# A change to a kernel

A Trainium2 kernel in raw Bass. Each change is traced through the code before it is run; then its result is given, and at the end why.

## The inputs

From the reference program:

~~~python
D_MODEL = 2048
BATCH = 1
SEQ = 256
DEPTH = 1
CHUNK = 64
D_MIX = D_MODEL
D_LRU = D_MIX // 2
D_POOL = D_MIX - D_LRU
LRU_HEADS = 16
LRU_HEAD_DIM = D_LRU // LRU_HEADS
CONV_WIDTH = 4
LRU_C = 8.0
POOL_WINDOWS = (2, 4, 8, 16)
POOL_GROUPS = len(POOL_WINDOWS)
POOL_GROUP_DIM = D_POOL // POOL_GROUPS
D_FF = ((8 * D_MODEL + 3 * 256 - 1) // (3 * 256)) * 256
N_MOD = 6
EPS = 1e-6
RET_HEADS = 4
RET_HEAD_DIM = 256
RET_WIDTH = RET_HEADS * RET_HEAD_DIM
RET_CHUNK = 128
RET_ROPE_THETA = 10000.0
MOBA_HEADS = 8
MOBA_HEAD_DIM = 128
MOBA_WIDTH = MOBA_HEADS * MOBA_HEAD_DIM
MOBA_BLOCK = 256
MOBA_TOPK = 3
MOBA_Q_CHUNK = 64
ROPE_THETA = 500000.0
ROT_DIM = MOBA_HEAD_DIM // 4
D_FF_2 = 5632
CONV_WIDTH_2 = 3
IN_SIZES = (RET_WIDTH, RET_WIDTH, RET_WIDTH, RET_WIDTH,
            MOBA_WIDTH, MOBA_WIDTH, MOBA_WIDTH,
            D_MODEL, D_MODEL)
IN_TOTAL = sum(IN_SIZES)
_drawn_inputs = setup_inputs
def setup_inputs(seed=0):
    out = dict(first_inputs(seed))
    for name, value in second_inputs(seed + 1).items():
        if name != "x":
            out[name + "_2"] = value
    return out
def setup_inputs(seed=0):
    import zlib
    import numpy as np
    out = dict(_drawn_inputs(seed))
    spreads = {}
    factors = {'g_norm_mix': 3.073,
     'b_conv': 3.804,
     'b_rg_a': 8.0,
     'b_rg_i': 8.0,
     'g_norm_ffn': 3.075,
     'ret_norm_w_2': 3.356,
     'conv_b_2': 8.0}
    for name, (base, spread) in spreads.items():
        noise = np.random.default_rng([zlib.crc32(name.encode()), seed]).standard_normal(out[name].shape)
        drawn = base * np.exp(spread * noise) if base else spread * noise
        out[name] = __import__('jax').numpy.asarray(drawn.astype(out[name].dtype))
    for name, factor in factors.items():
        out[name] = (out[name] * factor).astype(out[name].dtype)
    return out
~~~

## The kernel

This version passes the check below. Parts that the changes do not touch are left out, as marked.

~~~python
from contextlib import ExitStack
import concourse.bass as bass
import concourse.mybir as mybir
import numpy as np
F32 = mybir.dt.float32
F32R = mybir.dt.float32r
ACT = mybir.ActivationFunctionType
ALU = mybir.AluOpType
AX = mybir.AxisListType
P = 128
T = 256
D = 2048
DB = D // P
SLAB = 256
CHUNKS = 4
KT = DB // CHUNKS
RAW = 8
RING = 4
EPS = 1e-6
# ... lines 20 to 27 left out
N_MOD = 6
FFN_GROUPS = (8, 8, 6)
RET_HEADS, RET_DIM, RET_THETA = 4, 256, 10000.0
MOBA_HEADS, MOBA_DIM, MOBA_THETA = 8, 128, 500000.0
ROT = MOBA_DIM // 4
# ... lines 33 to 35 left out
OUT_SLABS = D // SLAB
# ... lines 37 to 44 left out
EARLY_RING = 4
LATE_RING = 2
HALF_SLABS = 8
# ... lines 48 to 55 left out
    at = list(range(HALF_CHUNKS))
# ... lines 57 to 89 left out
def build(nc, dram, out):
    ctx = ExitStack()
    def at(name, shape, offset, dt=F32):
        return nc.alloc_sbuf_tensor_at(name, shape, dt, offset=offset)
# ... lines 94 to 99 left out
    split = at("split", [P, RING, KT, 2, SLAB], place(RING * KT * 2 * SLAB * 4), F32R)
    H_AT = place(DB * 2 * T * 4)
    h_s = at("h_s", [P, DB, 2, T], H_AT, F32R)
    MID = place(DB * 2 * T * 4)
    x_t = at("x_t", [P, DB, T], place(DB * T * 4))
    low = at("low", [P, 2, 2, T], place(2 * 2 * T * 4))
    val_at = place(2 * 2 * T * 4)
    val = at("val", [P, 2, 2, T], val_at)
    val4 = at("val4", [P, 4, T], val_at)
    par = at("par", [P, N_PARAMS], place(N_PARAMS * 4))
    mod = at("mod", [P, N_MOD * DB], place(N_MOD * DB * 4))
    ident = at("ident", [P, P], place(P * 4))
    ones = at("ones", [P, P], place(P * 4))
# ... lines 113 to 121 left out
    inv_n = at("inv_n", [P, 16], place(64))
    s_max = at("s_max", [P, 2], place(32))
    s_neg = at("s_neg", [P, 2], place(32))
    s_sum = at("s_sum", [P, 2], place(32))
    s_inv = at("s_inv", [P, 2], place(32))
    SSQ = place(2048)
    ssq = at("ssq", [P, 2, T], SSQ)
    RSTD = place(1024)
    rstd = at("rstd", [P, T], RSTD)
    diag = at("diag", [P, 2, P], RSTD)
    F = place(0)
    mid_s = at("mid_s", [P, DB, 2, T], MID, F32R)
# ... lines 134 to 177 left out
    out_t = at("out_t", [P, DB, T], MID)
    assert F + 49504 <= nc.sbuf_usable_end, (F + 49504, nc.sbuf_usable_end)
    def col(name, k=0, n=1):
        a = PARAMS[name][0] + k
        return par[:, a:a + n]
    ps = ctx.enter_context(nc.psum_tensor("ps", [P, 2, 2, 512], F32))
    pm = [ctx.enter_context(nc.psum_tensor(f"pm{k}", [P, 512], F32)) for k in range(4)]
    def ada_slot(slot):
        return ride[:, slot, :, :] if slot < LATE_RING else ride_2[:, slot - LATE_RING, :, :]
    def ada_place(piece):
# ... lines 188 to 190 left out
        slot, turn = (piece - first_late) % LATE_RING, (piece - first_late) // LATE_RING
        before = first_late // EARLY_RING
        last = piece - LATE_RING if turn else first_late - EARLY_RING + slot
# ... lines 194 to 204 left out
    def sem(name):
        return ctx.enter_context(nc.semaphore(name))
    raw_loaded = [sem(f"raw_loaded{k}") for k in range(RAW)]
    hi_ready = sem("hi_ready")
    lo_ready = sem("lo_ready")
    chunk_used = sem("chunk_used")
    low_copied = sem("low_copied")
    evacuated = sem("evacuated")
# ... lines 213 to 217 left out
    constants = sem("constants")
    ada_loaded = [sem(f"ada_loaded{k}") for k in range(EARLY_RING)]
    c_ready = sem("c_ready")
    rows_ready = sem("rows_ready")
    add_loaded = [sem(f"add_loaded{k}") for k in range(OUT_ADD_RING)]
# ... lines 223 to 228 stand in the diff
    mod_ready = sem("mod_ready")
    squared = sem("squared")
    x_updated = sem("x_updated")
    ssq_added = sem("ssq_added")
    gf_squared = sem("gf_squared")
# ... lines 234 to 236 left out
    ssq_summed = sem("ssq_summed")
    var_ready = sem("var_ready")
    std_ready = sem("std_ready")
# ... lines 240 to 282 left out
    ret_hi = sem("ret_hi")
    ret_ready = sem("ret_ready")
    merged_t = sem("merged_t")
    merged_hi = sem("merged_hi")
    merged_ready = sem("merged_ready")
# ... lines 288 to 293 stand in the diff
    FFN_SPAN = sum(2 * n + OUT_SLABS for n in FFN_GROUPS)
    S_IN2 = S_FFN + FFN_SPAN
    S_MERGE = S_IN2 + IN2_SLABS
    S_OUT2 = S_MERGE + OUT_SLABS
    S_FFN2 = S_OUT2 + OUT_SLABS
    S_END = S_FFN2 + FFN_SPAN
    def groups(first):
        S, pairs = first, 0
# ... lines 302 to 306 left out
        for first in (S_FFN, S_FFN2):
# ... lines 308 to 313 left out
    def _(sp):
        sp.dma_start(par[:, :], dram["params"]).then_inc(params_loaded, 16)
        def load(pair, c, src, kt=KT):
            if not (isinstance(pair, int) and pair == 0):
                sp.wait_ge(lo_ready, 2 * CHUNKS * pair + c - RAW + 1)
            sp.dma_start(raw[:, c, 0:kt, :].rearrange("p k n -> p (k n)"), src).then_inc(raw_loaded[c], 16)
        def chunk(w, slab, c):
            return w[bass.ds(slab, 1), c].rearrange("a p n -> p (a n)")
        sp.dma_start(x_t[:, :, :], dram["x_fm"].rearrange("(b p) t -> p b t", p=P)).then_inc(x_loaded, 16)
        def load_ada(slot, n, i):
            part = ADA_ORDER[n]
            src = dram["w_ada"][2 * i * P:2 * i * P + 2 * P, part * ADA_COLS:(part + 1) * ADA_COLS]
            sp.dma_start(ada_slot(slot), src.rearrange("(k p) n -> p k n", p=P)).then_inc(ada_loaded[slot], 16)
        for piece in range(EARLY * PIECES):
            if piece >= EARLY_RING:
                sp.wait_ge(ada_multiplied, piece - EARLY_RING + 1)
            load_ada(piece % EARLY_RING, piece // PIECES, piece % PIECES)
        for G in range(RAW):
            slab, c = _early(G)
            load(0, G, dram["w_in"][slab, c])
        done_pairs = -(-(RIDE_SLABS * CHUNKS + RAW) // (2 * CHUNKS))
        for G in range(RAW, done_pairs * 2 * CHUNKS):
            for r, at in enumerate(RIDE_AT):
                if at == G - RAW:
                    piece = EARLY * PIECES + r
                    slot, _, free = ada_place(piece)
                    sp.wait_ge(ada_multiplied, free)
                    load_ada(slot, piece // PIECES, piece % PIECES)
            for j, at in enumerate(ADD_AT):
                if at == G - RAW:
                    where, slot, _ = add_slot(j)
                    if j == 0:
                        sp.wait_ge(chunk_used, CHUNKS * S_OUT)
                    elif j == OUT_ADDS:
                        sp.wait_ge(ada_multiplied, TENSOR_PARTS * PIECES)
                    if OUT_ADD_RING <= j < OUT_ADDS:
                        sp.wait_ge(ada_added, j - OUT_ADD_RING + 1)
                    elif j >= OUT_ADDS + FFN_ADD_RING:
                        sp.wait_ge(ada_added, j - FFN_ADD_RING + 1)
# ... lines 353 to 355 left out
                    sp.dma_start(where, src).then_inc(add_loaded[slot], 16)
            if G < 2 * HALF_CHUNKS:
                slab, c = _early(G)
                load(G // (2 * CHUNKS), G % (2 * CHUNKS), dram["w_in"][slab, c])
                continue
            S, c = G // CHUNKS, G % CHUNKS
# ... lines 362 to 385 left out
        with sp.Fori(0, OUT_SLABS // 2) as i:
            for c in range(2 * CHUNKS):
                w = (dram["w_ret_up_2"], dram["w_moba_up_2"])[c // 2 % 2]
                load(i + S_MERGE // 2, c, chunk(w, i * 2 + c // CHUNKS, c % 2))
        with sp.Fori(0, OUT_SLABS // 2) as i:
# ... lines 391 to 401 stand in the diff
        pool.memset(rg_a[:, :, :], 0.0).then_inc(constants, 1)
        pool.memset(rg_i[:, :, :], 0.0).then_inc(constants, 1)
        pool.memset(xr_pad[:, :, 0:PAD], 0.0).then_inc(constants, 1)
        pool.memset(pool_x[:, :, :, 0:WPAD], 0.0).then_inc(constants, 1)
        pool.memset(pool_a[:, :, 0:WPAD], 0.0).then_inc(constants, 1)
        for n in range(16):
            pool.memset(inv_n[:, n:n + 1], 1.0 / (n + 1)).then_inc(constants, 1)
        pool.dma_start(ident[:, :], dram["ident"]).then_inc(ident_loaded, 16)
# ... lines 410 to 415 left out
        pool.wait_ge(chunk_used, CHUNKS * S_FFN)
# ... lines 417 to 422 left out
    def _(pe):
        def slab(S, s, acts, kt=KT, guard=None, tok=False, rides=False, after=None):
            if not (isinstance(S, int) and S < 2):
                pe.wait_ge(evacuated, evac_count_of(S) - 1)
            for c in range(CHUNKS):
                if guard is not None:
                    guard(c)
                multiply(CHUNKS * S + c, c, s, acts, c * kt, kt, c == 0, c == CHUNKS - 1, tok)
                if rides:
                    ride_along(CHUNKS * S + c)
                if after is not None:
                    after(c)
        def multiply(G, slot, s, acts, k0, kt, first, last, tok=False, ready=None):
            pe.wait_ge(lo_ready, G + 1)
            for k in range(kt):
# ... lines 438 to 447 left out
                for b in range(2):
                    if tok:
                        mm = pe.matmul(ps[:, s, b, 0:SLAB], acts[:, k0 + k, 1, b * P:(b + 1) * P],
                                       split[:, slot, k, 0, :], start=False, stop=stop)
                    else:
                        mm = pe.matmul(ps[:, s, b, 0:T], split[:, slot, k, 1, b * P:(b + 1) * P],
                                       acts[:, k0 + k, 0, :], start=False, stop=stop)
            mm.then_inc(chunk_used, 1)
        offset = [HALF_SLABS]
        def evac_count_of(S):
            return S + offset[0]
        def multiply_ada(piece):
# ... lines 460 to 465 left out
            for e in range(2):
                k = 2 * i + e
                for h in range(2):
                    g = 32 * (2 * h + e)
                    mm = pe.matmul(pm[2 + n % 2][g:g + 1, :], c_act[:, k:k + 1], src[:, e, 512 * h:512 * h + 512],
                                   start=(i == 0), stop=(i == PIECES - 1))
            mm.then_inc(ada_multiplied, 1)
        def turn_ada(n):
            pe.wait_ge(row_copied, n + 1)
            for j in range(4):
                mm = pe.matmul(pm[2 + n % 2][:, 2 * j:2 * j + 2], row[:, j * P:(j + 1) * P], sel[:, :],
                               start=True, stop=True)
            mm.then_inc(ada_turned, 1)
        def turn_sums(n):
# ... lines 480 to 482 left out
            for j in range(8):
                block = sums[:, j * P:(j + 1) * P] if ADA_ORDER[n] < ADA_FIRST else \
                    sums.rearrange("q (p j) -> q j p", j=8)[:, j, :]
                mm = pe.matmul(pm[2 + n % 2][:, j:j + 1], block, ones[:, 0:1], start=True, stop=True)
            mm.then_inc(ada_turned, 1)
        def ride_along(G):
            for r, at in enumerate(RIDE_AT):
                if at == G:
                    multiply_ada(EARLY * PIECES + r)
            for n, at in LAST_RIDE.items():
                if at + 2 == G and n != 3:
                    turn_ada(n)
            for n, at in LAST_ADD.items():
# ... lines 496 to 508 stand in the diff
                    sum_squares(n)
                pe.wait_ge(h_ready, DB * k + KT * (c + 1))
            return guard
        pe.wait_ge(constants, 1)
# ... lines 513 to 520 left out
        def gates(q):
# ... lines 522 to 526 left out
            for b in range(2):
                blk = 2 * q + b
                pe.matmul(pm[b][:, 0:T], rg_a[:, blk, :], xc[:, blk, :], start=True, stop=True)
                mm = pe.matmul(pm[b][:, T:2 * T], rg_i[:, blk, :], xc[:, blk, :], start=True, stop=True)
            mm.then_inc(gates_mm, 1)
        def pool_product(g):
# ... lines 533 to 537 left out
            for b in range(2):
                for k in range(2):
                    mm = pe.matmul(pm[0][:, b * T:(b + 1) * T], w_pool[:, g, k, b * P:(b + 1) * P],
                                   pool_x[:, g, k, WPAD:], start=(k == 0), stop=(k == 1))
            mm.then_inc(pool_mm, 1)
        def half_slab(E, after=None):
            if E >= 2:
                pe.wait_ge(evacuated, E - 1)
            for c in range(2):
                k0 = KT * (2 * (E // HALF_SLABS) + c)
                if E % HALF_SLABS == 0:
                    pe.wait_ge(h_ready, k0 + KT)
                multiply(2 * E + c, (2 * E + c) % RING, E % 2, h_s, k0, KT, c == 0, c == 1)
                ride_along(2 * E + c)
        for E in range(HALF_SLABS):
            half_slab(E)
        turn_ada(3)
        for q in range(IN_SLABS):
            if q < HALF_SLABS:
                half_slab(HALF_SLABS + q)
            else:
                slab(S_IN + q, q % 2, h_s, rides=True)
            if 1 <= q <= 4:
                gates(q - 1)
            if q == 6:
                pool_product(0)
            if 8 <= q <= 10:
# ... lines 565 to 581 stand in the diff
                if c == 0:
                    pe.wait_ge(evacuated, evac_count_of(gu + s) - 1)
                multiply(G, G % RING, s, h_s, c * KT, KT, c == 0, c == CHUNKS - 1,
                         ready=DB + c * KT if s == 0 else None)
        def ffn(first, k_h, n_sq, h_s, mid_s, n_in=None):
            for g, gu, n, down, kt, pairs in groups(first):
                done = 0
                if g == 0:
# ... lines 590 to 592 left out
                    for i in range(first == S_FFN, done):
                        for s in range(2):
                            slab(gu + 2 * i + s, s, h_s, guard=normed(k_h, n_in) if i + s == 0 else None,
                                 rides=first == S_FFN)
                with pe.Fori(done, n) as i:
                    slab(i * 2 + gu, 0, h_s)
                    slab(i * 2 + gu + 1, 1, h_s)
                def hidden(c):
# ... lines 601 to 611 stand in the diff
            if j == 0:
                pe.wait_ge(tables_loaded, 16 * 5)
            if j >= 1:
                pe.wait_ge(rotated, j)
            pe.matmul(pm[0][0:ROT, :], perm[:, :], qk_m[0:ROT, 2 * (j % 4):2 * (j % 4) + 2, j // 4, :],
# ... lines 617 to 624 left out
        def moba_turn(h):
# ... lines 626 to 629 left out
            for j in range(3):
                mm = pe.transpose(pm[2][:, j * P:(j + 1) * P], prob[:, h % 2, j * P:(j + 1) * P], ident[:, :])
            mm.then_inc(turned, 1)
# ... lines 633 to 640 left out
        def ret_score(h):
# ... lines 642 to 646 left out
            for k in range(2):
                mm = pe.matmul(pm[0][:, T:3 * P], qk_r[:, h, 1, k, P:T], qk_r[:, h, 0, k, P:T],
                               start=(k == 0), stop=(k == 1))
            mm.then_inc(ret_scores, 1)
        def ret_out(h):
# ... lines 652 to 655 left out
            for e in range(2):
                c0 = h * RET_DIM + e * P
                pe.matmul(pm[1][:, e * T:(e + 1) * T], v_r[:, 0, c0:c0 + P], prob[:, h % 2, 0:T], start=True, stop=False)
                mm = pe.matmul(pm[1][:, e * T + P:(e + 1) * T], v_r[:, 1, c0:c0 + P], prob[:, h % 2, T:3 * P],
                               start=False, stop=True)
            mm.then_inc(ret_mm, 1)
        def ret_sum(h):
# ... lines 663 to 666 left out
            pe.matmul(pm[2][:, 0:T], ones[:, :], val[:, 0, 1, :], start=False, stop=True).then_inc(ret_summed, 1)
        for q in range(IN2_SLABS):
# ... lines 669 to 672 left out
            if q == 2:
                pe.wait_ge(rstd_ready, 1)
                pe.wait_ge(ident_loaded, 16)
                for b in range(2):
                    mm = pe.matmul(pm[3][:, b:b + 1], rstd_h[:, b * P:(b + 1) * P], ident[:, 0:1], start=True, stop=True)
                mm.then_inc(rstd_turned, 1)
# ... lines 679 to 692 left out
        with pe.Fori(0, OUT_SLABS) as m:
            for s, acts in ((0, o_r), (1, o_m)):
                pe.wait_ge(evacuated, m * 2 + HALF_SLABS + S_MERGE + s - 1)
                for c in range(2):
                    multiply(m * CHUNKS + CHUNKS * S_MERGE + 2 * s + c, 2 * s + c, s, acts, c * KT, KT, c == 0, c == 1)
        offset[0] = HALF_SLABS + OUT_SLABS
# ... lines 699 to 705 left out
        ffn(S_FFN2, 3, 4, mid_s, h_s, n_in=3)
    @block.scalar
    def _(act):
        def convert(pair, s, c, kt=KT):
            G = 2 * CHUNKS * pair + CHUNKS * s + c
            act.wait_ge(raw_loaded[CHUNKS * s + c], 16 * (pair + 1))
            if not (isinstance(pair, int) and G < RING):
                act.wait_ge(chunk_used, G - RING + 1)
            act.activation(split[:, c, 0:kt, 0, :], raw[:, CHUNKS * s + c, 0:kt, :], ACT.Copy).then_inc(hi_ready, 1)
        def copy_low(E, s, used):
            act.wait_ge(chunk_used, used)
            if not (isinstance(E, int) and E < 2):
# ... lines 718 to 724 stand in the diff
                else:
                    convert(pair + 1, 0, c, kt_next)
# ... lines 727 to 736 stand in the diff
                act.wait_ge(ada_turned, n)
            act.activation(row[:, :], pm[2 + n % 2][:, :], ACT.Copy).then_inc(row_copied, 1)
        def copy_rides(G):
            for n, at in LAST_RIDE.items():
                if at + 1 == G and n != 3:
                    copy_row(n)
        def square(n, j, pre=None):
            act.wait_ge(x_updated, OUT_SLABS * (n - 1) + j + 1)
            if pre is not None:
                k_h, dst, gains = pre
                for b in range(2 * j, 2 * j + 2):
                    act.activation(dst[:, b, 0, :], x_t[:, b, :], ACT.Copy, scale=gains[:, b:b + 1]).then_inc(norm_hi, 1)
                if k_h == 2:
                    for b in range(2):
                        sq = act.activation(sq_gf[:, j % 2, b, :], x_t[:, 2 * j + b, :], ACT.Square,
                                            scale=col("g_norm_final", 2 * j + b))
                    sq.then_inc(gf_squared, 1)
            act.activation(val[:, j % 2, :, :], x_t[:, 2 * j:2 * j + 2, :], ACT.Square).then_inc(squared, 1)
        def root(n):
            act.wait_ge(var_ready, n + 1)
# ... lines 757 to 769 stand in the diff
        act.activation(c_act[:, :], col("c", 0, DB), ACT.Silu).then_inc(c_ready, 1)
        act.wait_ge(x_loaded, 16)
        for j in range(OUT_SLABS):
            if j >= 2:
                act.wait_ge(ssq_added, j - 1)
            act.activation(val[:, j % 2, :, :], x_t[:, 2 * j:2 * j + 2, :], ACT.Square).then_inc(squared, 1)
# ... lines 776 to 785 left out
        def half_turn(E, mid=None):
            for c in range(2):
                G = 2 * E + c
# ... lines 789 to 796 left out
        for E in range(HALF_SLABS):
# ... lines 798 to 801 left out
        def sigmoids(q):
            act.wait_ge(gates_mm, q + 1)
            for b in range(2):
                blk = 2 * q + b
                act.activation(gate_r[:, blk, :], pm[b][:, 0:T], ACT.Sigmoid, bias=col("b_rg_a", blk))
                last = act.activation(gate_i[:, blk, :], pm[b][:, T:2 * T], ACT.Sigmoid, bias=col("b_rg_i", blk))
            last.then_inc(gates_read, 1)
        def lru_decay(half):
# ... lines 810 to 815 left out
            for blk in range(4 * half, 4 * half + 4):
                last = act.activation(gate_r[:, blk, :], gate_r[:, blk, :], ACT.Exp, scale=lam_8[:, blk:blk + 1])
            last.then_inc(decays, 1)
# ... lines 819 to 838 left out
        def gelu(j):
            act.wait_ge(evacuated, HALF_SLABS + 8 + j + 1)
            act.activation(val[:, j % 2, :, :], val[:, j % 2, :, :], ACT.Gelu_apprx_tanh).then_inc(gelu_ready, 1)
        def y_high(j):
            act.wait_ge(y_full, j + 1)
            act.activation(mid_s[:, LB + 2 * j:LB + 2 * j + 2, 0, :], xc[:, 2 * j:2 * j + 2, :], ACT.Copy).then_inc(y_hi, 1)
        def pool_high(g):
# ... lines 846 to 848 left out
            for b in range(2):
                ins = act.activation(mid_s[:, 2 * g + b, 0, :], pm[0][:, b * T:(b + 1) * T], ACT.Copy,
                                     scale=col("ls_pool", 2 * g + b))
            ins.then_inc(pool_hi, 1)
        for q in range(IN_SLABS):
            if q < HALF_SLABS:
                half_turn(HALF_SLABS + q, first_mid(q))
            else:
                turn(q // 2, q % 2, mid=first_mid(q))
        gelu(3)
        y_high(3)
        act.activation(s_inv[:, :], inv_n[:, 0:2], ACT.Sqrt)
        for q in range(OUT_SLABS):
            def mid(c):
# ... lines 863 to 871 stand in the diff
                    pair = i + gu // 2
                    def up_mid(c):
                        if c == 0 and first == S_FFN:
                            act.wait_ge(evacuated, pair * 2 + (HALF_SLABS + 1))
# ... lines 876 to 884 left out
                if first == S_FFN and g == 0:
# ... lines 886 to 891 left out
                    act.wait_ge(evacuated, gu + HALF_SLABS + 1)
# ... lines 893 to 896 left out
                elif g == 0:
                    done = 1
                    hidden_pair(0, mid=lambda slab, c: root(3) if (slab, c) == (0, 2) else None)
                with act.Fori(done, n - 1) as i:
# ... lines 901 to 906 stand in the diff
                        turn(i + down // 2, 1)
                else:
                    for q in range(OUT_SLABS):
                        def mid(c):
                            if c == 0 and q >= 1:
                                square(n_sq, q - 1, pre)
                        if q < OUT_SLABS - 1:
                            turn((down + q) // 2, q % 2, mid, kt_next=kt)
                        elif down + q + 1 < S_END:
# ... lines 916 to 923 stand in the diff
            act.activation(prob[:, h % 2, 0:P], prob[:, h % 2, 0:P], ACT.Exp, bias=s_neg[:, 0:1], scale=MOBA_DIM ** -0.5,
                           accum_out=s_sum[:, 0:1])
            act.activation(prob[:, h % 2, P:3 * P], prob[:, h % 2, P:3 * P], ACT.Exp, bias=s_neg[:, 1:2], scale=MOBA_DIM ** -0.5,
                           accum_out=s_sum[:, 1:2]).then_inc(exped, 1)
# ... lines 928 to 935 left out
        def ret_square(h):
            act.wait_ge(ret_mm, h + 1)
            act.wait_ge(act_done, FB // 2 + min(2 * h + 1, 4) + max(2 * h - 3, 0))
            act.activation(val[:, 0, :, :].rearrange("p b t -> p (b t)"), pm[1][:, :], ACT.Square).then_inc(ret_squared, 1)
        def ret_root(h):
            act.wait_ge(ret_var, h + 1)
            act.activation(rstd[:, :], rstd[:, :], ACT.Sqrt).then_inc(ret_std, 1)
# ... lines 943 to 962 left out
        for q in range(IN2_SLABS):
# ... lines 964 to 968 left out
            if q >= 28:
                k = q - 28
                sg, j = (sig_r, k) if k < 8 else (sig_m, k - 8)
                act.wait_ge(evacuated, HALF_SLABS + S_IN2 + q + 1)
                act.activation(sg[:, 2 * j:2 * j + 2, :], val[:, q % 2, :, :], ACT.Sigmoid).then_inc(act_done, 1)
        for m in range(OUT_SLABS):
            pair, s = (S_MERGE + m) // 2, m % 2
# ... lines 976 to 982 left out
            copy_low(HALF_SLABS + S_MERGE + 2 * m + 1, 1, CHUNKS * (S_MERGE + m) + 4)
            act.wait_ge(merged_t, m + 1)
            act.activation(h_s[:, 2 * m:2 * m + 2, 0, :], val[:, 0, :, :], ACT.Copy).then_inc(merged_hi, 1)
        offset[0] = HALF_SLABS + OUT_SLABS
        pre_2 = (3, mid_s, col("ffn_norm_w_2", 0, DB))
        for q in range(OUT_SLABS):
# ... lines 989 to 995 stand in the diff
        def own(ins):
            ins.then_inc(dve_step, 1)
            dve.wait_ge(dve_step, steps.next())
        def convert(pair, s, c, kt=KT):
            G = 2 * CHUNKS * pair + CHUNKS * s + c
# ... lines 1001 to 1008 stand in the diff
                ins = dve.tensor_tensor(dst, both, plus, ALU.add)
            elif scale is None:
                ins = dve.tensor_tensor(dst, ps[:, s, :, 0:T], both, ALU.add)
            else:
                own(dve.tensor_tensor(both, ps[:, s, :, 0:T], both, ALU.add))
                if scale == "columns":
                    for b in range(2):
                        ins = dve.tensor_scalar(dst[:, b, :], both[:, b, :], rstd_col[:, b:b + 1], None, ALU.mult)
                else:
                    ins = dve.tensor_tensor(dst, both, scale[:, :].unsqueeze(1).to_broadcast([P, 2, T]), ALU.mult)
            ins.then_inc(evacuated, 1)
            dve.wait_ge(evacuated, E + 1)
        offset = [HALF_SLABS]
        def turn(pair, s, dst, mid=None, kt_next=KT, scale=None):
            for c in range(CHUNKS):
                if s == 0:
                    convert(pair, 1, c, kt_next)
                else:
                    convert(pair + 1, 0, c, kt_next)
                if mid is not None:
                    mid(c)
            evacuate(2 * pair + s + offset[0], s, dst, scale)
        def finish_ada(n):
            part = ADA_ORDER[n]
            dve.wait_ge(ada_turned, n + 1)
            dve.tensor_tensor(mod[:, part * 8:part * 8 + 8].rearrange("p (h j) -> p h j", h=2),
                              pm[2 + n % 2][:, 0:8].rearrange("p (j h) -> p h j", h=2),
                              col("b_ada", part * 8, 8).rearrange("p (h j) -> p h j", h=2), ALU.add).then_inc(mod_ready, 1)
        def add_rides(G):
            for j, at in enumerate(ADD_AT):
                if at == G:
# ... lines 1040 to 1044 left out
                    else:
                        dve.wait_ge(ada_added, j)
                        dve.scalar_tensor_tensor(out=sums, in0=piece, scalar=c_act[:, k:k + 1], in1=sums,
                                                 op0=ALU.mult, op1=ALU.add).then_inc(ada_added, 1)
# ... lines 1049 to 1054 left out
        def finish_rides(G):
            for n, at in LAST_RIDE.items():
                if at + 3 == G and n != 3:
                    finish_ada(n)
            add_rides(G)
        def add_squares(n, j):
            dve.wait_ge(squared, OUT_SLABS * n + j + 1)
# ... lines 1062 to 1069 stand in the diff
            if n == 2:
                own(dve.tensor_scalar(rstd_h[:, :], pm[1][:, T:2 * T], 1.0 / D, None, ALU.mult))
                var = dve.scalar_tensor_tensor(out=rstd_h[:, :], in0=rstd[:, :], scalar=EPS, in1=rstd_h[:, :],
                                               op0=ALU.mult, op1=ALU.add)
            var.then_inc(var_ready, 1)
        def inverse(n):
            dve.wait_ge(std_ready, n + 1)
            own(dve.reciprocal(rstd[:, :], rstd[:, :]))
        def inv_rms(n):
            variance(n)
            inverse(n)
# ... lines 1081 to 1085 left out
        def norm_low(k, shift, b):
            dve.wait_ge(norm_hi, DB * k + b + 1)
            dve.scalar_tensor_tensor(out=h_s[:, b, 1, :], in0=scaled(k, b),
                                     scalar=mod[:, shift * DB + b:shift * DB + b + 1],
                                     in1=h_s[:, b, 0, :].bitcast(F32), op0=ALU.add, op1=ALU.subtract).then_inc(h_ready, 1)
        def norm(k, shift, blocks, after=lambda b: None):
            for b in blocks:
                norm_scaled(k, b).then_inc(norm_t, 1)
                if b > blocks[0]:
                    norm_low(k, shift, b - 1)
                    after(b - 1)
            norm_low(k, shift, blocks[-1])
            after(blocks[-1])
            dve.wait_ge(h_ready, DB * k + blocks[-1] + 1)
        def residual(S, gate, k, dst_val):
            for b in range(2):
                xs = x_t[:, 2 * k + b, :]
                if gate is None:
                    ins = dve.tensor_tensor(xs, xs, dst_val[:, b, :], ALU.add)
                else:
                    ins = dve.scalar_tensor_tensor(out=xs, in0=dst_val[:, b, :],
# ... lines 1107 to 1115 left out
        dve.nop().then_inc(rows_ready, 1)
# ... lines 1117 to 1132 left out
        own(dve.scalar_tensor_tensor(out=lam_p[:, :], in0=lam_p[:, :], scalar=1.0, in1=lam_z[:, :],
                                     op0=ALU.add, op1=ALU.mult))
        own(dve.tensor_scalar(lam_e[:, :], lam, 0.0, None, ALU.min))
        own(dve.scalar_tensor_tensor(out=lam_z[:, :], in0=lam_p[:, :], scalar=-2.0, in1=lam_e[:, :],
                                     op0=ALU.mult, op1=ALU.add))
# ... lines 1138 to 1158 left out
        for E in range(HALF_SLABS):
# ... lines 1160 to 1201 left out
        def recurrence(half):
# ... lines 1203 to 1205 left out
            for blk in range(4 * half, 4 * half + 4):
                ins = dve.tensor_tensor_scan(out=xc[:, blk, :], data0=gate_r[:, blk, :], data1=gate_i[:, blk, :],
# ... lines 1208 to 1213 left out
        def y_low(j):
            dve.wait_ge(y_hi, j + 1)
            dve.tensor_tensor(mid_s[:, LB + 2 * j:LB + 2 * j + 2, 1, :], xc[:, 2 * j:2 * j + 2, :],
                              mid_s[:, LB + 2 * j:LB + 2 * j + 2, 0, :].bitcast(F32), ALU.subtract).then_inc(y_ready, 1)
        def windows(g):
# ... lines 1219 to 1227 left out
            for b in range(2):
                ins = dve.tensor_tensor(head[:, b, :], head[:, b, :], inv_n[:, 0:w - 1], ALU.mult)
# ... lines 1230 to 1235 left out
        def pool_low(g):
            dve.wait_ge(pool_hi, g + 1)
            for b in range(2):
                ins = dve.scalar_tensor_tensor(out=mid_s[:, 2 * g + b, 1, :], in0=pm[0][:, b * T:(b + 1) * T],
                                               scalar=col("ls_pool", 2 * g + b), in1=mid_s[:, 2 * g + b, 0, :].bitcast(F32),
                                               op0=ALU.mult, op1=ALU.subtract)
            ins.then_inc(pool_ready, 1)
# ... lines 1243 to 1261 left out
        for q in range(IN_SLABS):
            if q < HALF_SLABS:
                E, mid = HALF_SLABS + q, first_mid(q)
# ... lines 1265 to 1275 left out
        def pre_low(pre, j):
            k_h, dst, gains = pre
            for b in range(2 * j, 2 * j + 2):
                dve.wait_ge(norm_hi, DB * k_h + b + 1)
                dve.scalar_tensor_tensor(out=dst[:, b, 1, :], in0=x_t[:, b, :], scalar=gains[:, b:b + 1],
# ... lines 1281 to 1287 stand in the diff
                dve.tensor_copy(ssq_gf[:, :, :], sq_gf[:, 0, :, :]).then_inc(gf_added, 1)
            else:
                dve.wait_ge(gf_added, j)
                dve.tensor_tensor(ssq_gf[:, :, :], ssq_gf[:, :, :], sq_gf[:, j % 2, :, :], ALU.add).then_inc(gf_added, 1)
        def residual_turn(S, k, gate, n_norm, pair, s, kt_next=KT, mid=None, last=False, pre=None):
            two = pre is not None and pre[0] == 2
            end = n_norm == 4
            late = two and k == OUT_SLABS - 1
            def both(c):
                if c == 1 and k >= 1:
                    if pre is not None:
                        pre_low(pre, k - 1)
                    if not late:
                        add_squares(n_norm, k - 1)
                    if end:
                        gained(k - 1)
                if c == 2 and k >= 1 and two and not late:
# ... lines 1305 to 1315 stand in the diff
                    pre_low(pre, k)
                if late:
                    add_squares(n_norm, k - 1)
# ... lines 1319 to 1326 stand in the diff
                    y_low(3)
                finish_rides(CHUNKS * (S_OUT + q) + c)
            return mid
        dve.wait_ge(mod_ready, 6)
        for q in range(OUT_SLABS):
            residual_turn(S_OUT + q, q, 2, 1, (S_OUT + q) // 2, q % 2, mid=out_mid(q))
# ... lines 1333 to 1346 stand in the diff
            for j in range(CONV_2):
                tap = CONV_2 - 1 - j
                for b in range(2):
                    src = up_pad[:, s, b, tap:tap + T]
                    k = i * 2 + (base + b)
                    w = par[:, bass.ds(k + (PARAMS["conv_w_2"][0] + tap * 2 * FB), 1)]
                    dst = conv_o[:, s, b, :]
                    if j == 0:
                        bias = par[:, bass.ds(k + PARAMS["conv_b_2"][0], 1)]
                        ins = dve.tensor_scalar(dst, src, w, bias, ALU.mult, ALU.add)
                    else:
                        ins = dve.scalar_tensor_tensor(out=dst, in0=src, scalar=w, in1=dst, op0=ALU.mult, op1=ALU.add)
# ... lines 1359 to 1361 left out
        def ffn(first, n_sq, gate, mid_s=mid_s, pre=None):
            scale = rstd if first == S_FFN2 else None
            for g, gu, n, down, kt, pairs in groups(first):
                h0 = (first == S_FFN2) * (FB // 2) + pairs
                def hidden_pair(i, kt_next=KT, mid=None):
                    pair = i + gu // 2
# ... lines 1368 to 1437 left out
        ffn(S_FFN, 2, 5, pre=(2, h_s, gain))
# ... lines 1439 to 1538 left out
        for q in range(IN2_SLABS):
# ... lines 1540 to 1556 left out
            elif q < 28:
                dve.nop().then_inc(qkv_stored, 1)
        for m in range(OUT_SLABS):
            pair, s = (S_MERGE + m) // 2, m % 2
# ... lines 1561 to 1574 left out
            dve.tensor_tensor(val[:, 0, :, :], val[:, 0, :, :], val[:, 1, :, :], ALU.add).then_inc(merged_t, 1)
            dve.wait_ge(merged_hi, m + 1)
            dve.tensor_tensor(h_s[:, 2 * m:2 * m + 2, 1, :], val[:, 0, :, :],
                              h_s[:, 2 * m:2 * m + 2, 0, :].bitcast(F32), ALU.subtract).then_inc(merged_ready, 1)
        offset[0] = HALF_SLABS + OUT_SLABS
        dve.wait_ge(merged_ready, OUT_SLABS)
        own(dve.memset(up_pad[:, :, :, 0:PAD_2], 0.0))
# ... lines 1582 to 1591 stand in the diff
    a = w.reshape(k // (kt * P), kt, P, n // SLAB, SLAB).transpose(3, 0, 2, 1, 4)
    if order is not None:
        a = a[order]
    return np.ascontiguousarray(a).reshape(n // SLAB, k // (kt * P), P, kt * SLAB)
def tables():
# ... lines 1597 to 1638 left out
        at = 0
# ... lines 1640 to 1653 left out
~~~

## The check

Each version is built for the chip and then run in the instruction-level simulator with its race detector on. The run must end, and the outputs must be finite and agree with the reference within bounds. A version can fail by a data race, a semaphore race, a deadlock, NaN or inf, wrong values, a read of memory that it has not written, or a refusal by the build. The simulator fills memory that was never written with NaN and refuses most reads of bytes that still belong to an earlier tile.

## Change 1, to the kernel above

~~~diff
--- before.py
+++ after.py
@@ -223,6 +223,9 @@
     ada_added = sem("ada_added")
     diag_ready = sem("diag_ready")
     rstd_spread = sem("rstd_spread")
+    half_done = sem("half_done")
+    x_half = sem("x_half")
+    half_squared = sem("half_squared")
     ada_multiplied = sem("ada_multiplied")
     row_copied = sem("row_copied")
     ada_turned = sem("ada_turned")
@@ -288,6 +291,8 @@
     out_ready = sem("out_ready")
     stored = sem("stored")
     dve_step = sem("dve_step")
+    OUT_BLOCKS = ((0, 4), (4, 4), (8, 4), (12, 2), (14, 2))
+    SSQ_BEFORE = (0, 8, 15, 23, 31)
     S_IN = 0
     S_OUT = S_IN + IN_SLABS
     S_FFN = S_OUT + OUT_SLABS
@@ -391,11 +396,11 @@
             for c in range(2 * CHUNKS):
                 load(i + S_OUT2 // 2, c, chunk(dram["w_out_2"], i * 2 + c // CHUNKS, c % CHUNKS))
         stream_ffn(dram["w_ffn_a_2"], dram["w_ffn_b_2"], [dram[f"w_ffn_down_2{g}"] for g in range(3)], S_FFN2, 0)
-        for j in range(4):
+        for j, (at, n) in enumerate(OUT_BLOCKS):
             sp.wait_ge(out_ready, j + 1)
-            sp.dma_start(out.rearrange("(b p) t -> p b t", p=P)[:, 4 * j:4 * j + 4, :], out_t[:, 4 * j:4 * j + 4, :])\
+            sp.dma_start(out.rearrange("(b p) t -> p b t", p=P)[:, at:at + n, :], out_t[:, at:at + n, :])\
               .then_inc(stored, 16)
-        sp.wait_ge(stored, 64)
+        sp.wait_ge(stored, 16 * len(OUT_BLOCKS))
     @block.gpsimd
     def _(pool):
         pool.memset(ones[:, :], 1.0).then_inc(constants, 1)
@@ -496,13 +501,48 @@
                 if at + 2 == G:
                     turn_sums(n)
         def sum_squares(n):
-            pe.wait_ge(ssq_added, OUT_SLABS * (n + 1))
+            pe.wait_ge(ssq_added, SSQ_BEFORE[n] + OUT_SLABS)
             if n == 2:
                 pe.wait_ge(gf_added, OUT_SLABS)
                 pe.matmul(pm[1][:, T:2 * T], ones[:, :], ssq_gf[:, 0, :], start=True, stop=False)
                 pe.matmul(pm[1][:, T:2 * T], ones[:, :], ssq_gf[:, 1, :], start=False, stop=True)
             pe.matmul(pm[1][:, 0:T], ones[:, :], ssq[:, 0, :], start=True, stop=False)
             pe.matmul(pm[1][:, 0:T], ones[:, :], ssq[:, 1, :], start=False, stop=True).then_inc(ssq_summed, 1)
+        def closing(S, s, acts, kt, n, turn):
+            pe.wait_ge(evacuated, evac_count_of(S) - 1)
+            for c in range(CHUNKS):
+                G = CHUNKS * S + c
+                pe.wait_ge(lo_ready, G + 1)
+                order = [(k, b) for k in range(kt) for b in range(2)]
+                if c == CHUNKS - 1:
+                    order.sort(key=lambda kb: kb[1])
+                for k, b in order:
+                    weights, x = split[:, c, k, :, b * P:(b + 1) * P], acts[:, c * kt + k, :, :]
+                    first, last = c == 0 and k == 0, c == CHUNKS - 1 and k == kt - 1
+                    pe.matmul(ps[:, s, b, 0:T], weights[:, 0, :], x[:, 0, :], start=first, stop=False)
+                    pe.matmul(ps[:, s, b, 0:T], weights[:, 0, :], x[:, 1, :], start=False, stop=False)
+                    mm = pe.matmul(ps[:, s, b, 0:T], weights[:, 1, :], x[:, 0, :], start=False, stop=last)
+                    if last and b == 0:
+                        mm.then_inc(half_done, 1)
+                mm.then_inc(chunk_used, 1)
+                if S < S_FFN:
+                    ride_along(G)
+            halves = [(b, slice(b * P, (b + 1) * P)) for b in range(2)]
+            pe.wait_ge(ssq_added, SSQ_BEFORE[n] + OUT_SLABS - 1)
+            for k in range(2):
+                for b, tokens in halves:
+                    pe.matmul(pm[1][:, b:b + 1], ssq[:, k, tokens], ones[:, 0:1], start=(k == 0 and b == 0), stop=False)
+            pe.wait_ge(half_squared, turn + 1)
+            for b, tokens in halves:
+                pe.matmul(pm[1][:, b:b + 1], val[:, s, 0, tokens], ones[:, 0:1], start=False, stop=False)
+            pe.wait_ge(squared, OUT_SLABS * (n + 1))
+            for b, tokens in halves:
+                mm = pe.matmul(pm[1][:, b:b + 1], val[:, s, 1, tokens], ones[:, 0:1], start=False, stop=(b == 1))
+            mm.then_inc(ssq_summed, 1)
+            for b, tokens in halves:
+                pe.wait_ge(diag_ready, 2 * turn + b + 1)
+                pe.matmul(pm[1][:, T + b * P:T + (b + 1) * P], ones[:, :], diag[:, b, :], start=True, stop=True)\
+                  .then_inc(rstd_spread, 1)
         def normed(k, n=None):
             def guard(c):
                 if n is not None and c == 2:
@@ -565,17 +605,9 @@
                 pool_product(q - 7)
         def mixed(c):
             pe.wait_ge(pool_ready if c < 2 else y_ready, 2 * (c % 2 + 1))
-        for q in range(OUT_SLABS):
+        for q in range(OUT_SLABS - 1):
             slab(S_OUT + q, q % 2, mid_s, guard=mixed if q == 0 else None, rides=True)
-        pe.wait_ge(ssq_added, OUT_SLABS * 2)
-        for b in range(2):
-            for k in range(2):
-                mm = pe.matmul(pm[1][:, b:b + 1], ssq[:, k, b * P:(b + 1) * P], ones[:, 0:1], start=(k == 0), stop=(k == 1))
-        mm.then_inc(ssq_summed, 1)
-        pe.wait_ge(diag_ready, 1)
-        for b in range(2):
-            mm = pe.matmul(pm[1][:, T + b * P:T + (b + 1) * P], ones[:, :], diag[:, b, :], start=True, stop=True)
-        mm.then_inc(rstd_spread, 1)
+        closing(S_OUT + OUT_SLABS - 1, 1, mid_s, KT, 1, 0)
         def first_pair(gu):
             for i in range(2 * CHUNKS):
                 G, s, c = CHUNKS * gu + i, i % 2, i // 2
@@ -601,11 +633,13 @@
                     pe.wait_ge(mid_ready, (first == S_FFN2) * (FB // 2) + pairs + -(-kt * (c + 1) // 2))
                 slab(down, 0, mid_s, kt, guard=hidden)
                 slab(down + 1, 1, mid_s, kt)
-                with pe.Fori(1, OUT_SLABS // 2) as i:
+                ends = first == S_FFN2 and g == len(FFN_GROUPS) - 1
+                with pe.Fori(1, OUT_SLABS // 2 - ends) as i:
                     slab(i * 2 + down, 0, mid_s, kt)
                     slab(i * 2 + down + 1, 1, mid_s, kt)
-            if first == S_FFN2:
-                sum_squares(n_sq)
+                if ends:
+                    slab(down + OUT_SLABS - 2, 0, mid_s, kt)
+                    closing(down + OUT_SLABS - 1, 1, mid_s, kt, n_sq, 1)
         ffn(S_FFN, 1, 2, h_s, mid_s)
         def swap(j):
             pe.wait_ge(qkv_stored, j + 1)
@@ -718,7 +752,7 @@
                 act.wait_ge(evacuated, E - 1)
             act.activation(low[:, s, :, :], ps[:, s, :, T:2 * T], ACT.Copy).then_inc(low_copied, 1)
         offset = [HALF_SLABS]
-        def turn(pair, s, mid=None, kt_next=KT):
+        def turn(pair, s, mid=None, kt_next=KT, closes=False):
             for c in range(CHUNKS):
                 if s == 0:
                     convert(pair, 1, c, kt_next)
@@ -727,10 +761,8 @@
                 if mid is not None:
                     mid(c)
             S = 2 * pair + s
-            copy_low(S + offset[0], s, CHUNKS * S + CHUNKS)
-        def last_turn(pair, s):
-            S = 2 * pair + s
-            copy_low(S + offset[0], s, CHUNKS * S + CHUNKS)
+            if not closes:
+                copy_low(S + offset[0], s, CHUNKS * S + CHUNKS)
         def copy_row(n):
             act.wait_ge(ada_multiplied, PIECES * (n + 1))
             if n >= 1:
@@ -757,13 +789,18 @@
             if n == 2:
                 act.activation(rstd_h[:, :], rstd_h[:, :], ACT.Sqrt)
             act.activation(rstd[:, :], rstd[:, :], ACT.Sqrt).then_inc(std_ready, 1)
+        def closing_squares(n, s, turn):
+            act.wait_ge(x_half, turn + 1)
+            act.activation(val[:, s, 0, :], x_t[:, DB - 2, :], ACT.Square).then_inc(half_squared, 1)
+            act.wait_ge(x_updated, OUT_SLABS * n)
+            act.activation(val[:, s, 1, :], x_t[:, DB - 1, :], ACT.Square).then_inc(squared, 1)
+            act.wait_ge(var_ready, n + 1)
+            act.activation(s_sum[:, :], s_sum[:, :], ACT.Sqrt).then_inc(std_ready, 1)
         def norm_block(k, shift, b):
             act.wait_ge(norm_t, DB * k + b + 1)
             act.activation(h_s[:, b, 0, :], scaled(k, b), ACT.Identity,
                            bias=mod[:, shift * DB + b:shift * DB + b + 1]).then_inc(norm_hi, 1)
-        def norm(n, k, shift):
-            act.wait_ge(var_ready, n + 1)
-            act.activation(s_sum[:, :], s_sum[:, :], ACT.Sqrt).then_inc(std_ready, 1)
+        def norm(k, shift):
             for b in range(DB):
                 norm_block(k, shift, b)
         act.wait_ge(params_loaded, 16)
@@ -863,9 +900,9 @@
                 if c == 0 and q >= 1:
                     square(1, q - 1)
                 copy_rides(CHUNKS * (S_OUT + q) + c)
-            turn((S_OUT + q) // 2, q % 2, mid)
-        square(1, OUT_SLABS - 1)
-        norm(1, 1, 3)
+            turn((S_OUT + q) // 2, q % 2, mid, closes=q == OUT_SLABS - 1)
+        closing_squares(1, 1, 0)
+        norm(1, 3)
         def ffn(first, n_sq, pre=None):
             for g, gu, n, down, kt, pairs in groups(first):
                 def hidden_pair(i, kt_next=KT, mid=None):
@@ -901,6 +938,8 @@
                     hidden_pair(i)
                 hidden_pair(n - 1, kt)
                 last_group = g == len(FFN_GROUPS) - 1
+                if last_group and n_sq == 4:
+                    act.activation(s_inv[:, :], inv_n[:, 0:2], ACT.Sqrt)
                 if not last_group:
                     with act.Fori(0, OUT_SLABS // 2) as i:
                         turn(i + down // 2, 0)
@@ -916,8 +955,9 @@
                             turn((down + q) // 2, q % 2, mid)
                         else:
                             square(n_sq, q - 1)
-                            last_turn((down + q) // 2, q % 2)
-                    square(n_sq, OUT_SLABS - 1, pre)
+                            closing_squares(n_sq, q % 2, 1)
+                    if n_sq == 2:
+                        square(n_sq, OUT_SLABS - 1, pre)
         ffn(S_FFN, 2, (2, h_s, gain))
         def moba_exp(h):
             act.wait_ge(maxed, h + 1)
@@ -989,7 +1029,6 @@
             turn((S_OUT2 + q) // 2, q % 2, lambda c: square(3, q - 1, pre_2) if c == 0 and q >= 1 else None)
         square(3, OUT_SLABS - 1, pre_2)
         ffn(S_FFN2, 4)
-        root(4)
     @block.vector
     def _(dve):
         steps = Steps()
@@ -1001,8 +1040,9 @@
             dve.wait_ge(hi_ready, G + 1)
             dve.tensor_tensor(split[:, c, 0:kt, 1, :], raw[:, CHUNKS * s + c, 0:kt, :],
                               split[:, c, 0:kt, 0, :].bitcast(F32), ALU.subtract).then_inc(lo_ready, 1)
+        unsplit = [0]
         def evacuate(E, s, dst, scale=None, plus=None):
-            dve.wait_ge(low_copied, E + 1)
+            dve.wait_ge(low_copied, E + 1 - unsplit[0])
             both = low[:, s, :, :]
             if plus is not None:
                 own(dve.tensor_tensor(both, ps[:, s, :, 0:T], both, ALU.add))
@@ -1062,8 +1102,35 @@
             if j == 0:
                 dve.tensor_copy(ssq[:, :, :], val[:, 0, :, :]).then_inc(ssq_added, 1)
             else:
-                dve.wait_ge(ssq_added, OUT_SLABS * n + j)
+                dve.wait_ge(ssq_added, SSQ_BEFORE[n] + j)
                 dve.tensor_tensor(ssq[:, :, :], ssq[:, :, :], val[:, j % 2, :, :], ALU.add).then_inc(ssq_added, 1)
+        def closing_residual(n, s, gate, turn):
+            for b in range(2):
+                if b == 0:
+                    dve.wait_ge(half_done, turn + 1)
+                else:
+                    dve.wait_ge(chunk_used, CHUNKS * (S_OUT + OUT_SLABS if n == 1 else S_END))
+                xs = x_t[:, DB - 2 + b, :]
+                if gate is None:
+                    ins = dve.tensor_tensor(xs, ps[:, s, b, 0:T], xs, ALU.add)
+                else:
+                    ins = dve.scalar_tensor_tensor(out=xs, in0=ps[:, s, b, 0:T],
+                                                   scalar=mod[:, gate * DB + DB - 2 + b:gate * DB + DB - 1 + b],
+                                                   in1=xs, op0=ALU.mult, op1=ALU.add)
+                ins.then_inc(x_half if b == 0 else x_updated, 1)
+            dve.wait_ge(x_half, turn + 1)
+            dve.wait_ge(x_updated, OUT_SLABS * n)
+            unsplit[0] += 1
+            dve.nop().then_inc(evacuated, 1)
+        def closing_rms(n, turn, between=lambda: None):
+            dve.wait_ge(ssq_summed, n + 1)
+            dve.tensor_scalar(s_sum[:, :], pm[1][:, 0:2], 1.0 / D, EPS, ALU.mult, ALU.add).then_inc(var_ready, 1)
+            dve.wait_ge(std_ready, n + 1)
+            own(dve.reciprocal(s_sum[:, :], s_sum[:, :]))
+            for b in range(2):
+                dve.tensor_scalar(diag[:, b, :], ident[:, :], s_sum[:, b:b + 1], None, ALU.mult).then_inc(diag_ready, 1)
+            between()
+            dve.wait_ge(rstd_spread, 2 * turn + 2)
         def variance(n):
             dve.wait_ge(ssq_summed, n + 1)
             var = dve.tensor_scalar(rstd[:, :], pm[1][:, 0:T], 1.0 / D, EPS, ALU.mult, ALU.add)
@@ -1281,7 +1348,8 @@
                                          in1=dst[:, b, 0, :].bitcast(F32), op0=ALU.mult, op1=ALU.subtract).then_inc(h_ready, 1)
         def gained(j):
             for b in range(2 * j, 2 * j + 2):
-                dve.tensor_scalar(out_t[:, b, :], x_t[:, b, :], col("final_norm_w_2", b), None, ALU.mult)
+                ins = dve.tensor_scalar(out_t[:, b, :], x_t[:, b, :], col("final_norm_w_2", b), None, ALU.mult)
+            return ins
         def add_gf_squares(j):
             dve.wait_ge(gf_squared, j + 1)
             if j == 0:
@@ -1305,11 +1373,16 @@
                     add_gf_squares(k - 1)
                 if mid is not None:
                     mid(c)
-            if last:
-                both(1)
-                evacuate(2 * pair + s + offset[0], s, val[:, s, :, :])
-            else:
-                turn(pair, s, val[:, s, :, :], mid=both, kt_next=kt_next)
+            if n_norm in (1, 4) and k == OUT_SLABS - 1:
+                if last:
+                    both(1)
+                else:
+                    for c in range(CHUNKS):
+                        convert(pair + 1, 0, c, kt_next)
+                        both(c)
+                closing_residual(n_norm, s, gate, n_norm == 4)
+                return
+            turn(pair, s, val[:, s, :, :], mid=both, kt_next=kt_next)
             residual(S, gate, k, val[:, s]).then_inc(x_updated, 1)
             if k == OUT_SLABS - 1:
                 if pre is not None:
@@ -1319,8 +1392,6 @@
                     add_gf_squares(k - 1)
                     add_gf_squares(k)
                 add_squares(n_norm, k)
-                if end:
-                    gained(k)
         def out_mid(q):
             def mid(c):
                 if c == 0 and q == 0:
@@ -1333,14 +1404,7 @@
         dve.wait_ge(ident_loaded, 16)
         dve.wait_ge(mod_ready, 10)
         modulated_gain(4, "g_norm_ffn", 0, DB)
-        dve.wait_ge(ssq_summed, 2)
-        dve.tensor_scalar(s_sum[:, :], pm[1][:, 0:2], 1.0 / D, EPS, ALU.mult, ALU.add).then_inc(var_ready, 1)
-        dve.wait_ge(std_ready, 2)
-        own(dve.reciprocal(s_sum[:, :], s_sum[:, :]))
-        for b in range(2):
-            ins = dve.tensor_scalar(diag[:, b, :], ident[:, :], s_sum[:, b:b + 1], None, ALU.mult)
-        ins.then_inc(diag_ready, 1)
-        dve.wait_ge(rstd_spread, 1)
+        closing_rms(1, 0)
         norm(1, 3, range(DB))
         def conv_2(s, i):
             base = s * FB
@@ -1582,10 +1646,10 @@
         for q in range(OUT_SLABS):
             residual_turn(S_OUT2 + q, q, None, 3, (S_OUT2 + q) // 2, q % 2, pre=(3, mid_s, col("ffn_norm_w_2", 0, DB)))
         ffn(S_FFN2, 4, None, mid_s=h_s)
-        inv_rms(4)
-        for j in range(4):
-            blocks = out_t[:, 4 * j:4 * j + 4, :]
-            dve.tensor_tensor(blocks, blocks, rstd[:, :].unsqueeze(1).to_broadcast([P, 4, T]), ALU.mult).then_inc(out_ready, 1)
+        closing_rms(4, 1, lambda: own(gained(OUT_SLABS - 1)))
+        for at, n in OUT_BLOCKS:
+            blocks = out_t[:, at:at + n, :]
+            dve.tensor_tensor(blocks, blocks, pm[1][:, T:2 * T].unsqueeze(1).to_broadcast([P, n, T]), ALU.mult).then_inc(out_ready, 1)
     ctx.close()
 def chunked(w, kt=KT, order=None):
     k, n = w.shape
~~~

### Trace

1. Hunks in order.
- Three semaphores: `half_done`, `x_half`, `half_squared`.
- Constants `OUT_BLOCKS` and `SSQ_BEFORE = (0, 8, 15, 23, 31)`.
- SP stores five pieces of `out_t` on `stored`.
- PE: `sum_squares` uses the new base; new `closing` writes `ps[:, s, b, 0:T]` and `pm[1]`, reads `split`, `ssq`, `val`, `diag`.
- PE: the mix-out loop stops one slab early and ends in `closing`; the last group of the second FFN is cut likewise.
- ACT: `turn` gains `closes`, `last_turn` goes, `closing_squares` arrives, `norm` loses its root, a Sqrt into `s_inv` is added, `root(4)` goes.
- DVE: `unsplit` lowers the `low_copied` wait; `closing_residual` and `closing_rms` arrive; `gained` returns its instruction; `residual_turn` branches; the tail reads `pm[1]` instead of `rstd`.

2. `ssq_added` count. Norm 0 adds 8. Norm 1 adds j = 0..6, so 7, total 15. Norms 2 and 3 add 8 each: 23, 31. Norm 4 adds 7: 38. `SSQ_BEFORE[n]` matches at each n. `closing` waits `SSQ_BEFORE[n] + OUT_SLABS - 1`, which is 15 and 38. `sum_squares` waits 8, 23 and 31 for n = 0, 2, 3. Inside `add_squares`, n = 2, j = 1 waits 16, which is the copy of j = 0. The counts agree.

3. Does add 6 happen before DVE blocks on the closing slab? In `residual_turn` with k = 7, `both(1)` runs `add_squares(n_norm, 6)` because `late` is false for n = 1 and 4. It precedes `closing_residual`. It needs `squared` 15 (or 39): ACT issues `square(1, 6)` in `mid` at c == 0 of q = 7, and `square(n_sq, q - 1)` before `closing_squares` at n = 4. Both come before ACT waits on `x_half`. No cycle.

4. The closing matmuls, n = 1, s = 1. `ps` is `[P, 2, 2, 512]` F32, so each (s, b) is one 2 KiB bank. `start=first` is true at c = 0, k = 0 once for each b, in separate banks. All three products go to columns 0:256, so no low half has to be added later. For c < 3 the final `mm` is (k = 3, b = 1). At c = 3 the sort puts every b = 0 first; (3, 0) increments `half_done`, and (3, 1) increments `chunk_used`. These are two different instructions.

5. Could DVE read a bank that PE is writing? `closing_residual` at b = 0 waits `half_done >= turn + 1` and reads bank (1, 0); PE is then only in bank (1, 1). At b = 1 it waits `chunk_used` at `CHUNKS * S_FFN` or `CHUNKS * S_END`, the closing slab's last chunk: half slabs give 16 × 2 = 32 chunks, equal to 8 full slabs, so the numbering holds. Before n = 1's residual, DVE also does `convert(pair + 1, 0, 3)`, whose ACT half waits on that same chunk; this costs overlap only, and PE needs nothing from either engine to finish that chunk beyond earlier conversions. No bank conflict.

6. DVE operand rules: `scalar_tensor_tensor` and `tensor_tensor` there take one PSUM input and `xs` in SBUF. The tail multiplies `out_t` in SBUF by a broadcast of `pm[1][:, T:2 * T]`, again a single PSUM tensor. The Trainium skill's PSUM page allows only one such input, so both are legal.

7. The accumulation in `pm[1][:, 0:2]`. Only (k = 0, b = 0) has `start`. Column 1 then begins with `start=False`. By the Trainium skill's PSUM page, a `first_mm` clears bits over the whole 2 KiB bank on the quadrants written; the output spans 128 partitions, so column 1's first matmul overwrites and later ones add. Each column gets four terms: `ssq` k = 0, 1 and blocks 14 and 15. `ssq` already holds slabs 0..6 in its two halves, so the sum is all 16 blocks. Column 0 never sees `stop`; the page says `last_mm` acts as 0x0. The later `start=True` spread matmuls clear bits, not data, and follow `diag_ready`, which follows DVE's read of columns 0:2.

8. Is `val[:, 1]` free when ACT writes squares of block 14? Its last readers are slab 5's residual and `add_squares(n, 5)`, the latter in `both(1)` of k = 6. `add_squares(n, 6)` waits on that add's `ssq_added`, and `x_half` comes later on DVE. ACT waits `x_half`. Block 15 waits `x_updated` at 8n, that is 8 and 32, the true totals. PE reads after `half_squared` (1, 2) and `squared` (16, 40), both exact. The next writers of `val` follow `ssq_summed`, carried by the last of PE's reads. Ordered.

9. The skipped copy of the low half. ACT's `closes` omits one `low_copied` and DVE's `unsplit[0]` becomes 1 while the code is traced, so every later `evacuate(E)` waits E, exactly the number of copies made through index E. `evacuated` must still advance: `dve.nop().then_inc(evacuated, 1)`. A nop's increment can fire before earlier engine work finishes, per the Trainium skill's PSUM page. Here `x_half` and `x_updated` are awaited first, so both PSUM reads are complete. `copy_low`'s `evacuated` waits and PE's `evac_count_of(S) - 1` stay valid. A direct `low_copied` wait in the omitted lines cannot be checked.

10. PE's cut loops. `Fori(1, OUT_SLABS // 2 - ends)` gives i = 1, 2 in the last group: slabs 2..5; then slab 6, then `closing` of slab 7 with kt = 3. Elsewhere i = 1..3 as before. ACT's last q calls `closing_squares`; n = 2 keeps its `square` with `pre`. The call into DVE's `residual_turn` from `ffn` is in omitted lines; the printed branch handles `last`.

11. Root and spread. `var_ready`, `std_ready` and `ssq_summed` each get one increment per n. ACT's Sqrt, removed from `norm`, stands in `closing_squares`. `s_sum` passes DVE, ACT, DVE under those waits, and `own` guards the reciprocal. `diag_ready` reaches 1, 2 then 3, 4; PE waits 2·turn + b + 1; `rstd_spread` reaches 2 then 4 and DVE waits 2·turn + 2. Each PE read of `diag[:, b, :]` follows its own increment.

12. `diag` overlays `rstd`: both are 1024 bytes at `RSTD`. At n = 4 is `rstd` still needed? Its last printed FFN2 use is DVE's own `scale` in the hidden evacuations, each ended by the `evacuated` wait. The tail no longer reads `rstd`. The overlay is safe.

13. Tail. `own(gained(7))` runs after `x_updated` was awaited and before the multiplies. Blocks 0..13 were written before those waits. `OUT_BLOCKS` covers 4+4+4+2+2 = 16 blocks; five `out_ready` increments; `stored` waits 80, the full total of five DMAs. The extra ACT Sqrt reads `inv_n`, filled at start, and its `s_inv` result has no printed later reader.

14. Weighing. No printed line leads to a fault. The riskiest new access is DVE's read of bank (1, 0) while PE fills (1, 1), closed by `dve.wait_ge(half_done, turn + 1)` with the b-sorted last chunk. What is left is an unseen use of `low_copied` or of the FFN2 call site. The forecast is that the version passes.

Verdict before the run: it passes the check (chance of passing: 84 in 100).

### Result

The version passed the check.

## Why change 1 passed

A near version failed with a data race:

~~~text
RaceCondition: Single-core race (core 0)
READ(out_t_119) without proper synchronization with prior op WRITE(out_t_119) which is DVE instruction #2294, but this READ is only synchronized with DVE instructions through #2293.
Prior Instruction I-18538 : DVE TensorScalarPtr out=[dt.float32@out_t_119_set+3584:[[4096, 128], [1, 256]]] in=[dt.float32@x_t_52_set+3584:[[4096, 128], [1, 256]], dt.float32@par_56_set+638:[[640, 128], [1, 1]]] op0=AluOpType.mult reverse0=False op1=AluOpType.bypass reverse1=False apply_transpose=False is_tensor_scalar_addr=False is_scalar_tensor_tensor=False is_tensor_tensor_scan=False negate_second_output=False 
[cut]
~~~

From that version to this one:

~~~diff
--- before.py
+++ after.py
@@ -1349,5 +1349,6 @@
         def gained(j):
             for b in range(2 * j, 2 * j + 2):
-                dve.tensor_scalar(out_t[:, b, :], x_t[:, b, :], col("final_norm_w_2", b), None, ALU.mult)
+                ins = dve.tensor_scalar(out_t[:, b, :], x_t[:, b, :], col("final_norm_w_2", b), None, ALU.mult)
+            return ins
         def add_gf_squares(j):
             dve.wait_ge(gf_squared, j + 1)
@@ -1646,5 +1647,5 @@
             residual_turn(S_OUT2 + q, q, None, 3, (S_OUT2 + q) // 2, q % 2, pre=(3, mid_s, col("ffn_norm_w_2", 0, DB)))
         ffn(S_FFN2, 4, None, mid_s=h_s)
-        closing_rms(4, 1, lambda: gained(OUT_SLABS - 1))
+        closing_rms(4, 1, lambda: own(gained(OUT_SLABS - 1)))
         for at, n in OUT_BLOCKS:
             blocks = out_t[:, at:at + n, :]
~~~

The riskiest spot is the last pair of `out_t` blocks. The change drops `if end: gained(k)` and writes blocks 14 and 15 in `closing_rms`, after both `diag` instructions, through `between()`. The tail then multiplies `out_t` in place, reading those blocks in the piece `(14, 2)`.

`dve.wait_ge(rstd_spread, 2 * turn + 2)` cannot cover them: PE raises `rstd_spread` after waiting only on `diag_ready`, which DVE raised before `gained` ran. What holds is `own(gained(OUT_SLABS - 1))`: it increments `dve_step` on the returned block-15 instruction and waits for it.

The near version had the bare `gained(OUT_SLABS - 1)`. Its message names a write at offset 3584, and 3584 / 256 = 14, so block 14's multiply by `final_norm_w_2`, DVE #2294. Synchronization reached only #2293, which is likely the second `diag` instruction. The reader is cut off; it is likely the `(14, 2)` multiply.

The rule comes from the message. The vector engine page says that the DRAIN does not make a same-engine read after write safe, and it names a semaphore as one cure and an intervening Vector op as another. Blocks 0 to 13 are written before `closing_residual`, whose later `x_half` and `x_updated` increments DVE awaits.

On a chip. No chip run of this version is shown, and a pass in the simulator leaves that open.

The trace in hindsight. The forecast was right. Step 13 decided it, noting that `own(gained(7))` comes before the multiplies and that blocks 0..13 precede the earlier waits. It did not say that `rstd_spread` leaves this pair uncovered, so that `own` is the only cover; step 14 ranked the `half_done` bank read as riskier, though the near run failed on `out_t`. The counts hold: `ssq_added` 15 and 38, `squared` 16 and 40, `x_updated` 8 and 32, `stored` 80. Steps 9 and 10 left `low_copied` waits and the FFN2 call site open because those lines are left out; the pass settles both for the simulator.

To carry over. When an operation is moved between a producer's increment and a wait that answers that increment, check that its own completion is awaited before its result is read, even on the same Vector queue.
